# A change to a kernel

A Trainium2 kernel in raw Bass. Each change is traced through the code before it is run; then its result is given, and at the end why.

## The inputs

From the reference program:

~~~python
D_MODEL = 1024
BATCH = 1
SEQ = 512
DEPTH = 1
EPS = 1e-6
D_FF = 4 * D_MODEL
M_HEADS = 4
M_DV = D_MODEL // 8
M_DQK = M_DV // 2
M_CONV = 5
M_CHUNK = 128
A_HEADS = 4
A_NOPE = D_MODEL // 8
A_ROPE = D_MODEL // 16
A_DV = D_MODEL // 8
A_DH = A_NOPE + A_ROPE
Q_LORA = D_MODEL // 4
KV_LORA = D_MODEL // 8
ROPE_THETA = 10000.0
Q_BLOCK = 128
M_QK_W = M_HEADS * M_DQK
M_V_W = M_HEADS * M_DV
N_GATES = 4 * M_HEADS
D_MIX = M_HEADS * M_DV + A_HEADS * A_DV
IN_WIDTHS = (M_QK_W, M_QK_W, M_V_W, M_V_W, N_GATES, Q_LORA, KV_LORA, A_ROPE)
D_IN = M_QK_W * 2 + M_V_W * 2 + N_GATES + Q_LORA + KV_LORA + A_ROPE
MIX_WIDTH = D_MODEL
RET_HEADS = 4
RET_DK = MIX_WIDTH // (2 * RET_HEADS)
RET_DV = MIX_WIDTH // (2 * RET_HEADS)
RET_WIDTH = RET_HEADS * RET_DV
RET_CHUNK = 128
DIFF_HEADS = 4
DIFF_DQK = MIX_WIDTH // (4 * DIFF_HEADS)
DIFF_DV = 2 * DIFF_DQK
DIFF_WIDTH = DIFF_HEADS * DIFF_DV
IN_COLS = sum(IN_SPLITS)
IN_OFFSETS = [int(o) for o in np.cumsum(IN_SPLITS)[:-1]]
def setup_inputs(seed=0):
    out = dict(first_inputs(seed))
    for name, value in second_inputs(seed + 1).items():
        if name != "x":
            out[name + "_2"] = value
    return out
def setup_inputs(seed=0):
    import zlib
    import numpy as np
    out = dict(_drawn_inputs(seed))
    spreads = {}
    factors = {'g_mix_norm': 3.108,
     'conv_b': 23.535,
     'g_mlstm_out': 4.918,
     'g_cq': 8.0,
     'g_ckv': 8.0,
     'g_q': 8.0,
     'g_k': 8.0,
     'norm_mix_g_2': 3.096,
     'diff_subln_g_2': 34.26,
     'norm_ffn_g_2': 22.719,
     'final_norm_g_2': 7.124,
     'g_ffn_norm': 3.625}
    for name, (base, spread) in spreads.items():
        noise = np.random.default_rng([zlib.crc32(name.encode()), seed]).standard_normal(out[name].shape)
        drawn = base * np.exp(spread * noise) if base else spread * noise
        out[name] = __import__('jax').numpy.asarray(drawn.astype(out[name].dtype))
    for name, factor in factors.items():
        out[name] = (out[name] * factor).astype(out[name].dtype)
    return out
~~~

## The kernel

This version passes the check below. Parts that the changes do not touch are left out, as marked.

~~~python
from contextlib import ExitStack
import numpy as np
import concourse.bass as bass
from concourse import mybir
F32 = mybir.dt.float32
BF16 = mybir.dt.bfloat16
U32 = mybir.dt.uint32
I32 = mybir.dt.int32
ALU = mybir.AluOpType
ACT = mybir.ActivationFunctionType
AX = mybir.AxisListType
P = 128
T = 512
NT = T // P
D = 1024
KD = D // P
EPS = 1e-6
H = 4
DQK = 64
DV = 128
NC = T // P
TAPS = 5
A_NOPE, A_ROPE = 128, 64
A_DH = A_NOPE + A_ROPE
Q_LORA, KV_LORA = 256, 128
N_GATES = 16
D_FF = 4096
TAIL = N_GATES + Q_LORA + KV_LORA + A_ROPE
C_CQ, C_CKV, C_KPE = N_GATES, N_GATES + Q_LORA, N_GATES + Q_LORA + KV_LORA
ROWS = 36
RET_DK = 128
DIFF_D = 64
P_HEADS = 8
# ... lines 34 to 37 left out
CW = 512
FF_GROUPS = D_FF // CW
EX_GROUPS = N_KEYS // 4
RING = 4
# ... lines 42 to 60 left out
    at, cols = 0, []
# ... lines 62 to 78 left out
    def did(self, instruction):
        instruction.then_inc(self.sem, 1)
        self.n += 1
    def wait(self):
        self.eng.wait_ge(self.sem, self.n)
def build(nc, ins, out):
    ctx = ExitStack()
    with ctx:
        def sbuf(name, shape, dt=F32):
            return ctx.enter_context(nc.sbuf_tensor(name, shape, dt))
        def sem(name):
            return ctx.enter_context(nc.semaphore(name))
        x_sb = sbuf("x_sb", [P, NT, D])
        consts = sbuf("consts", [P, TABLE.shape[1]])
        ring = sbuf("ring", [P, RING, 4096])
        split = sbuf("split", [P, 2, 2, 4096], BF16)
        arena = sbuf("arena", [P, 20480])
        gains = sbuf("gains", [P, 64])
        small = sbuf("small", [P, 624])
        bcast = sbuf("bcast", [P, 1024])
        u_split = sbuf("u_split", [P, 2, 4096], BF16)
        ps = ctx.enter_context(nc.psum_tensor("ps", [P, 8, 512], F32))
# ... lines 101 to 104 left out
        ident = const("ident")
        iota = const("iota")
        mask = [const("mask_fw"), const("mask_bw")]
        def bank(i):
            return ps[:, i, :]
        def part(base, at, *shape, dt=F32):
            n = 1
            for s in shape:
                n *= s
            words = n if dt is not BF16 else n // 2
            a = base[:, at:at + words]
            if dt is not F32:
                a = a.bitcast(dt)
            if len(shape) > 1:
                names = "abcd"[:len(shape)]
                a = a.rearrange("p (%s) -> p %s" % (" ".join(names), " ".join(names)),
                                **dict(zip(names, shape)))
            return a
# ... lines 123 to 129 left out
        sumsq = small[:, 0:32]
        mean_eps = small[:, 32:64]
        rstd = small[:, 64:96]
        minus_half = small[:, 96:128]
        prev_max = small[:, 128:132]
        dec_rows = small[:, 132:136]
        dec_cols = small[:, 136:168].rearrange("p (a b) -> p a b", a=8)
        den = small[:, 168:176].rearrange("p (a b) -> p a b", a=2)
        den_t = small[:, 176:184].rearrange("p (a b) -> p a b", a=2)
        den_r = small[:, 184:192].rearrange("p (a b) -> p a b", a=2)
        row_max = small[:, 192:224]
        row_nmax = small[:, 224:256]
        row_sum = small[:, 256:288]
# ... lines 143 to 162 stand in the diff
        gate_cols = part(split_words, 5632, 4, NC, ROWS)
        conv_rows = part(split_words, 6208, T)
        state = part(split_words, 6720, 2, 3, 132)
        k_dec = part(split_words, 7512, 2, 3, DQK)
        conv_w = part(split_words, 7896, 4, 8)
        ones = part(split_words, 7936, P)
        qk_sumsq = small[:, 512:544].rearrange("p (t h) -> p t h", t=NT)
# ... lines 170 to 180 stand in the diff
        turns = part(u_room, 128, NT, A_ROPE // 2)
        angle_c = part(u_room, 256, NT, A_ROPE // 2)
# ... lines 183 to 189 stand in the diff
        xT_lo = part(arena, 6144, KD, T, dt=BF16)
        xn = part(arena, 0, NT, D)
        relu = part(arena, 8192, 2, T)
        hid = part(arena, 9216, 2, T)
# ... lines 194 to 197 left out
        rv = part(arena, 12288, NT, H * DV)
        rg = part(arena, 14336, NT, H * DV)
        dqT = part(arena, 16384, H, T)
        dkT = part(arena, 0, H, T)
        dv2 = part(arena, 2048, NT, H, DV)
        y2 = part(u_room, 0, NT, D)
# ... lines 204 to 267 left out
        sums_6 = [bcast[:, 0:512], bcast[:, 512:1024]]
        sums_7 = [small[:, 112:624], arena[:, 15872:16384]]
        split_flat = split[:, :, :, :].rearrange("p s h n -> p (s h n)")
        out_gain = part(arena, 0, D)
# ... lines 272 to 277 stand in the diff
        ring_in = [sem(f"ring_in{i}") for i in range(RING)]
        filled = sem("filled")
        own_v, own_a, own_p = sem("own_v"), sem("own_a"), sem("own_p")
        ssq_done, rstd_done = sem("ssq_done"), sem("rstd_done")
        xn_done, turned, turned_hi, turned_lo = sem("xn_done"), sem("turned"), sem("turned_hi"), sem("turned_lo")
        mm_done, mm_out = sem("mm_done"), sem("mm_out")
# ... lines 284 to 287 left out
        rows_ready, rows_exp, cols_turned, cols_done = sem("rows_ready"), sem("rows_exp"), sem("cols_turned"), sem("cols_done")
        scores_done, decay_in, decay_exp, probs_done = sem("scores_done"), sem("decay_in"), sem("decay_exp"), sem("probs_done")
        kdec_done, kv_done, state_done = sem("kdec_done"), sem("kv_done"), sem("state_done")
        num_done, num_out, inter_done, head_out = sem("num_done"), sem("num_out"), sem("inter_done"), sem("head_out")
# ... lines 292 to 303 left out
        dif_scores, dif_max, dif_exp, dif_probs, dif_turned, dif_out, dif_pv, dif_y = (
            sem(f"dif_{n}") for n in ("scores", "max", "exp", "probs", "turned", "out", "pv", "y"))
# ... lines 306 to 331 left out
        Z_ORDER = (3, 0, 1, 2)
# ... lines 333 to 375 left out
        def v_block(slot, e, c):
            return ring[:, slot, :].rearrange("p (b e d) -> p e b d", b=2, e=2)[:, e, :, c * 512:(c + 1) * 512]
# ... lines 378 to 380 left out
            at = 8192 + c * 4096 + h * 2048
            return split_flat[:, at:at + 2048].rearrange("p (j d) -> p j d", j=4)
        def pair_banks(p):
# ... lines 384 to 390 stand in the diff
            if stage == "out":
                return (0, 1, 4, 5)[k % 4]
            return ((0, 1, 6, 7, 4, 5, 0, 1) if stage == "mix2" else (0, 1, 4, 5, 6, 7, 0, 1))[k]
        def gate_banks(k):
            return ps[:, 2 * (k % 2):2 * (k % 2) + 2, :].rearrange("p b (t n) -> p (b t) n", t=4)
# ... lines 396 to 398 left out
        def _(sp):
            for t in range(NT):
                sp.dma_start(x_sb[:, t, :], ins["x"][0, t * P:(t + 1) * P, :]).then_inc(x_in[t], 16)
            sp.wait_ge(filled, 4)
            sp.dma_start(gains[:, G_MIX:G_MIX + KD], ins["g_mix_norm"][0].rearrange("(p k) -> p k", k=KD)).then_inc(mix_in, 16)
            sp.dma_start(ident, ins["table"][:, 0:P]).then_inc(mix_in, 16)
            sp.dma_start(pos_rows[0:NT, :].bitcast(I32), ins["positions"][0].rearrange("(t p) -> t p", p=P)).then_inc(mix_in, 16)
            w_in = ins["w_in"][0].rearrange("(p k) n -> p k n", k=KD)
            for p, c in enumerate(Z_ORDER):
                n = z_width(c)
                sp.dma_start(ring_chunk(p, n), w_in[:, :, c * CW:c * CW + n]).then_inc(ring_in[p], 16)
                if p == 0:
                    sp.dma_start(consts[:, P:], ins["table"][:, P:]).then_inc(const_in, 16)
                    sp.dma_start(conv_rows[0:TAPS, :], ins["conv_w"][0]).then_inc(small_in, 16)
                    sp.dma_start(conv_rows[TAPS:TAPS + 1, :], ins["conv_b"]).then_inc(small_in, 16)
                    sp.dma_start(gate_bias, ins["b_gates"].to_broadcast([P, 16])).then_inc(small_in, 16)
# ... lines 415 to 429 left out
                    sp.dma_start(rope_gain[:, 0, :], ins["g_q"][0:1, P:A_DH].to_broadcast([P, A_ROPE])).then_inc(small_in, 16)
                    sp.dma_start(rope_gain[:, 1, :], ins["g_k"][0:1, P:A_DH].to_broadcast([P, A_ROPE])).then_inc(small_in, 16)
                    sp.dma_start(lam_in, ins["diff_lambda_2"].to_broadcast([P, 4, DIFF_D])).then_inc(small_in, 16)
            sp.wait_ge(mm_done, 4)
            sp.dma_start(ring[:, 0, 0:1536].rearrange("p (k n) -> p k n", k=2),
                         ins["w_uq"][0].rearrange("(p k) n -> p k n", k=2)).then_inc(ring_in[0], 16)
            sp.dma_start(ring[:, 0, 1536:2560], ins["w_ukv"][0]).then_inc(ring_in[0], 16)
            w_out = ins["w_out"][0].rearrange("(p k) n -> p k n", k=KD)
            def load_out(c):
                sp.dma_start(ring_chunk(5 + c), w_out[:, :, c * CW:(c + 1) * CW]).then_inc(ring_in[1 + c], 16)
            w_ff1 = ins["w_ff1"][0].rearrange("(p k) n -> p k n", k=KD)
            w_ff2 = ins["w_ff2"][0].rearrange("(g p j) n -> g p (j n)", p=P, j=4)
            def load_ff1(g, slot):
# ... lines 443 to 454 stand in the diff
            peer_v = ins["peer_v_2"][0].rearrange("(p j) d -> p (j d)", p=P)
            def pre_load(n):
                if n >= 2:
                    sp.wait_ge(pre_lo, n - 1)
                sp.dma_start(pre_rows[:, n % 2, :], peer_u[:, n * D:(n + 1) * D]).then_inc(pre_in[n % 2], 16)
# ... lines 460 to 466 left out
            def pre_store(n):
                b = n % 2
                sp.wait_ge(pre_across[b], 32 * (n // 2) + 32)
                sp.dma_start(turned_dram[n // 4, :, n % 4 * 2 * D:(n % 4 + 1) * 2 * D],
# ... lines 471 to 503 left out
            def load_rows(table, g, slot):
                sp.dma_start(ring[:, slot, :], table[:, bass.ds(g * (4 * D), 4 * D)]).then_inc(ring_in[slot], 16)
# ... lines 506 to 509 left out
            def load_turned(g):
                for b in range(2):
                    sp.wait_ge(pre_stored[b], 32 * (g + 1))
                sp.dma_start(ring[:, g % RING, :].bitcast(BF16), turned_dram[g, :, :]).then_inc(ring_in[g % RING], 16)
# ... lines 514 to 525 left out
            def turn_rows(half):
                for h in range(2):
                    sp.dma_start_transpose(turned_u[:, h, 2 * half:2 * half + 2, :, :].rearrange("p j k e -> p (j k) e"),
                                           u_split[:, h, half * 2 * D:(half + 1) * 2 * D]).then_inc(u_across[half], 16)
# ... lines 530 to 602 left out
            sp.dma_start(out_gain, ins["final_norm_g_2"].unsqueeze(0).to_broadcast([P, D])).then_inc(out_gain_in, 16)
            for t in range(NT):
                sp.wait_ge(out_ready, t + 1)
                sp.dma_start(out[0, t * P:(t + 1) * P, :], out_rows[:, t, :]).then_inc(out_stored, 16)
            sp.wait_ge(out_stored, 16 * NT)
        @block.gpsimd
        def _(pool):
# ... lines 610 to 616 stand in the diff
            pool.memset(dec_rows, 0.0).then_inc(filled, 1)
            pool.memset(conv_in[:, :, 0:2], 0.0).then_inc(filled, 1)
            pool.memset(conv_in[:, :, T + 2:T + 4], 0.0).then_inc(filled, 1)
            def inverse_rms(n, width, ssq_count, at=0):
# ... lines 621 to 625 left out
            pool.wait_ge(filled, 9)
            for t in range(NT):
                inverse_rms(1, D, t + 1, t)
            pool.wait_ge(ssq_done, 3 * NT)
            own.did(pool.tensor_scalar(mean_eps[:, 16:20], sumsq[:, 16:20], 1.0 / Q_LORA, EPS, ALU.mult, ALU.add))
# ... lines 631 to 634 left out
            for t in range(NT):
                if t >= 2:
                    pool.wait_ge(qk_turned, t - 1)
                pool.tensor_copy(qk_tok[:, t % 2, H:2 * H, A_NOPE:A_DH],
                                 tail[:, t, C_KPE:TAIL].unsqueeze(1).to_broadcast([P, H, A_ROPE])).then_inc(pe_put, 1)
# ... lines 640 to 654 left out
            def split_low(s, s4):
                pool.wait_ge(w_hi, s + 1)
                pool.tensor_tensor(split[:, s4 % 2, 1, :], ring[:, (s4 + 5) % RING, :], split[:, s4 % 2, 0, :], ALU.subtract).then_inc(w_lo, 1)
# ... lines 658 to 691 left out
            def decayed_queries(h):
                if h >= 2:
                    pool.wait_ge(ret_o, h - 1)
                pool.tensor_tensor(ret_q[:, h % 2, :, :], rqT[:, h, :].rearrange("p (c i) -> p c i", c=NC),
                                   const("cross", h=H, i=P)[:, h, :].unsqueeze(1).to_broadcast([P, NC, P]), ALU.mult).then_inc(ret_qx, 1)
            for s in (22, 23, 24):
                split_low_quarters(s)
            pool.wait_ge(mm_out, MM["in2"] + 16)
# ... lines 700 to 732 left out
            def sums(t):
# ... lines 734 to 740 left out
                pool.tensor_tensor(sums_[:, :, 72:80], first[:, :, 8:16], second[:, :, 0:1].to_broadcast([P, P_HEADS, 8]), ALU.add).then_inc(cands, 1)
# ... lines 742 to 800 left out
            for q in range(4):
                cols = slice(q * 1024, (q + 1) * 1024)
                low_done = pool.tensor_tensor(u_split[:, 1, cols], ring[:, 1, cols], u_split[:, 0, cols], ALU.subtract)
            low_done.then_inc(w_lo, 1)
            for t in range(NT):
                inverse_rms(1, D, 73 + t, t)
        @block.scalar
        def _(act):
            own = Steps(act, own_a)
            squares = Steps(act, ssq_done)
            def sum_squares(src, spare, column):
                if squares.n:
                    squares.wait()
# ... lines 814 to 820 stand in the diff
                act.activation(hT[:, k, :], bank(first_bank(k)), ACT.Copy, scale=gains[:, G_MIX + k:G_MIX + k + 1]).then_inc(turned_hi, 1)
            act.wait_ge(angles, 2)
            act.activation(sin_t, angle, ACT.Sin).then_inc(rotary, 1)
            act.activation(cos_t, angle_c, ACT.Sin).then_inc(rotary, 1)
            act.wait_ge(mm_out, 4)
            for t in range(NT):
                sum_squares(tail[:, t, C_CQ:C_CKV], latent_sq, 16 + t)
            for t in range(NT):
# ... lines 829 to 835 stand in the diff
            def row_exp(i):
                r = (inter_row, em_row, w_row)[i]
                act.wait_ge(rows_ready, 2 + i)
                act.activation(r[0:ROWS, :], r[0:ROWS, :], ACT.Exp).then_inc(rows_exp, 1)
            def values_out(t):
                act.wait_ge(qk_put, t + 1)
                for b in range(2):
                    act.activation(v2[:, t, 2 * b:2 * b + 2, :], bank(4 + b).rearrange("p (h n) -> p h n", h=2)[:, :, A_NOPE:],
                                   ACT.Copy).then_inc(v_put, 1)
# ... lines 845 to 859 left out
            act.activation(t_row[0:ROWS, :], t_row[0:ROWS, :], ACT.Ln, bias=1.0).then_inc(f_log, 1)
            z_out(5)
            z_out(6)
            for i, b in enumerate((0, 1, 4)):
                act.wait_ge(turned, TURN["latent"] + i + 1)
                dst, gain = (cqT[:, i, :], G_CQ + i) if i < 2 else (ckvT, G_CKV)
                act.activation(dst, bank(b), ACT.Copy, scale=gains[:, gain:gain + 1]).then_inc(turned_hi, 1)
# ... lines 867 to 869 left out
            for t in range(NT):
# ... lines 871 to 873 left out
                if t == 1:
                    for f in range(2):
                        act.wait_ge(ktok_turned, f + 1)
                        act.activation(k_tok[:, :, f * P:(f + 1) * P], bank(6 + f).rearrange("p (t c) -> p t c", t=NT), ACT.Copy).then_inc(ktok_done, 1)
# ... lines 878 to 884 left out
            act.wait_ge(mm_out, 16)
            act.activation(o1, o1, ACT.Sigmoid).then_inc(o_sig, 1)
# ... lines 887 to 892 left out
            def out_high(c):
                act.wait_ge(ring_in[1 + c], arrived(1 + c, 1))
                act.activation(split[:, c, 0, :], ring[:, 1 + c, :], ACT.Copy).then_inc(w_hi, 1)
            for h in range(H):
                act.wait_ge(decay_in, h + 1)
                act.activation(decay, decay, ACT.Exp).then_inc(decay_exp, 1)
                attend_exp(4 * h)
                attend_exp(4 * h + 1)
                act.wait_ge(num_done, h + 1)
# ... lines 902 to 908 stand in the diff
                act.wait_ge(head_out, h + 1)
                for t in range(NT):
                    if h == H - 1 and t == 2:
                        attend_exp(4 * h + 3)
                    sum_squares(y1[:, t, h * DV:(h + 1) * DV], u_row[:, 0:P], h * NT + t)
# ... lines 914 to 931 left out
            def split_high(s, s4, rounds):
# ... lines 933 to 936 left out
                act.activation(split[:, s4 % 2, 0, :], ring[:, j4, :], ACT.Copy).then_inc(w_hi, 1)
            def turned_high(stage, gain, hi=xT_hi):
                for k in range(KD):
                    act.wait_ge(turned, TURN[stage] + k + 1)
                    act.activation(hi[:, k, :], bank(turn_bank(stage, k)), ACT.Copy, scale=gains[:, gain + k:gain + k + 1]).then_inc(turned_hi, 1)
            turned_high("out", G_Y1)
            split_high(2, 2, 1)
            for t in range(NT):
                act.wait_ge(mm_out, MM["out"] + NT + t + 1)
# ... lines 946 to 951 left out
            def pre_high(n2, b):
# ... lines 953 to 955 left out
                act.activation(pre_split[:, b, 0, :], pre_rows[:, b, :], ACT.Copy).then_inc(pre_hi, 1)
# ... lines 957 to 1000 left out
            def in2_out(n):
                act.wait_ge(mm_done, MM["in2"] + n + 1)
                act.activation(in2_place(*divmod(n, 4)), bank(2 + n % 2), ACT.Silu if n >= 24 else ACT.Copy).then_inc(mm_out, 1)
# ... lines 1004 to 1007 left out
            for i in range(H * NT):
# ... lines 1009 to 1013 left out
                if i == 0:
                    act.wait_ge(mm_out, MM["in2"] + 12)
# ... lines 1016 to 1026 left out
            def decayed_keys(i):
# ... lines 1028 to 1030 left out
                act.activation(ret_k[:, i % 2, :, :], bank(1).rearrange("p (c d) -> p c d", c=NC), ACT.Copy, scale=kdec[:, i:i + 1]).then_inc(ret_kd, 1)
# ... lines 1032 to 1035 left out
            def y2_high(n):
                k = Y2_BLOCKS[n]
                act.wait_ge(turned, TURN["out2"] + n + 1)
                act.activation(y2T[0][k], bank(Y2_BANKS[n]), ACT.Copy, scale=gains[:, G_Y2 + k:G_Y2 + k + 1]).then_inc(turned_hi, 1)
            def keys_across(b):
                act.wait_ge(keys_turned, b + 1)
                act.activation(keysT[:, 4 * b:4 * b + 4, :], bank(4 + b % 2).rearrange("p (g n) -> p g n", g=4), ACT.Copy).then_inc(keys_out, 1)
# ... lines 1043 to 1069 left out
            for t in range(NT):
                act.wait_ge(mm_out, MM["wq"] - NT + t + 1)
# ... lines 1072 to 1076 left out
            for n in range(16):
# ... lines 1078 to 1082 left out
                act.activation(half_q[:, n % 2, :], bank(2 + n % 2), ACT.Copy).then_inc(mm_out, 1)
# ... lines 1084 to 1114 left out
            def half_highs(i):
                slot, rounds = v_place(2 * i)
                act.wait_ge(ring_in[slot], arrived(slot, rounds))
                for c in range(2):
                    if i >= 1:
                        product_summed(act, 2 * i - 1, 5 + c)
                    src = ring[:, slot, :].rearrange("p (j d) -> p j d", j=4)[:, :, c * 512:(c + 1) * 512]
# ... lines 1122 to 1247 left out
            for j in range(4):
# ... lines 1249 to 1251 left out
                act.activation(last_hi[:, j, :], up_bank(j), ACT.Copy).then_inc(whole_hi_done, 1)
# ... lines 1253 to 1256 left out
            act.activation(u_split[:, 0, :], ring[:, slot, :], ACT.Copy).then_inc(w_hi, 1)
# ... lines 1258 to 1261 left out
        def _(pe):
# ... lines 1263 to 1276 left out
            def z_steps(n, first, last):
# ... lines 1278 to 1282 left out
                if n >= 2:
                    pe.wait_ge(mm_out, n - 1)
# ... lines 1285 to 1323 left out
            pe.transpose(bank(6)[:, 0:NT], pos_f[0:NT, :], ident[0:NT, 0:NT]).then_inc(pos_turned, 1)
# ... lines 1325 to 1347 left out
            for t in range(NT):
# ... lines 1349 to 1356 left out
                if t == 3:
# ... lines 1358 to 1366 left out
                    pe.wait_ge(rows_ready, 5)
                    for d in range(2):
                        for h in range(H):
                            r = 32 * d + h
                            mm = pe.matmul(bank(7)[:, 256 + (d * H + h) * NC:256 + (d * H + h + 1) * NC], ident[0:ROWS, r:r + 1].to_broadcast([ROWS, P]),
                                           dec_rows[0:ROWS, :], start=True, stop=True)
# ... lines 1373 to 1378 left out
                    project(t + 1)
            z_steps(15, 6, KD)
            def mlstm_scores(h):
                at = (h % 2) * DQK
# ... lines 1383 to 1405 stand in the diff
                pe.wait_ge(state_done, h + 1)
# ... lines 1407 to 1418 stand in the diff
                        mm = pe.matmul(bank(2 + d)[:, i * 129:(i + 1) * 129], qkT[at:at + DQK, h // 2, c * P:(c + 1) * P],
                                       state[at:at + DQK, d, i, 0:129], start=True, stop=True)
                mm.then_inc(inter_done, 1)
            def attend_score(i):
# ... lines 1423 to 1425 left out
                at = slice(h % 2 * A_ROPE, (h % 2 + 1) * A_ROPE)
# ... lines 1427 to 1429 left out
            def attend_turn(n):
# ... lines 1431 to 1433 left out
                for i in range(NT):
                    mm = pe.transpose(bank(6)[:, i * P:(i + 1) * P], att[:, n % 2, i * P:(i + 1) * P], ident)
# ... lines 1436 to 1500 left out
            def linear_chunk(s, done_before, feature_rows, hi=xT_hi, lo=xT_lo, turning=None, late=None, turned_next=False):
# ... lines 1502 to 1504 left out
                for r in range(4):
                    n = done_before + r
                    pe.wait_ge(mm_out, n - 1)
# ... lines 1508 to 1562 left out
            def in2_matmuls(first, last):
                for m in range(first, last):
                    n, step = divmod(m, 24)
                    c, r = divmod(n, 4)
                    s = S_IN2 + 3 + c
                    if step == 0:
# ... lines 1569 to 1571 left out
                        pe.wait_ge(mm_out, MM["in2"] + 11 + n)
# ... lines 1573 to 1605 left out
            pe.wait_ge(mm_out, MM["in2"] + 12)
# ... lines 1607 to 1628 left out
            def ret_value(h):
# ... lines 1630 to 1634 left out
                for c in range(NC):
                    dst = bank(5)[:, c * P:(c + 1) * P]
# ... lines 1637 to 1776 left out
            def gate_step(n):
# ... lines 1778 to 1780 left out
                for t in range(HB):
                    h, a, b = HB * n // HT % HOTS, (HB * n % HT + t) // 2, t % 2
                    dst = gate_banks(n)[:, t, :]
# ... lines 1784 to 1859 left out
        def _(dve):
# ... lines 1861 to 1896 left out
            dve.wait_ge(mm_out, 4)
            dve.wait_ge(small_in, 16 * SMALLS)
            for d in range(2):
                for kind in range(2):
                    at = (2 * d + kind) * H
                    dve.tensor_tensor(gate_pad[:, :, kind, 32 * d:32 * d + H], tail[:, :, at:at + H],
                                      gate_bias[:, at:at + H].unsqueeze(1).to_broadcast([P, NT, H]), ALU.add).then_inc(gates_padded, 1)
            dve.wait_ge(conv_turned, 1)
            own.did(dve.tensor_copy(conv_w[:, :, 0:6], bank(4)[:, 0:32].rearrange("p (f t) -> p f t", f=4)[:, :, 0:6]))
            R = slice(0, ROWS)
            DIR = (slice(0, H), slice(32, 32 + H))
            dve.wait_ge(rstd_done, 5)
            for t in range(NT):
                dve.tensor_scalar(tail[:, t, C_CQ:C_CKV], tail[:, t, C_CQ:C_CKV], rstd[:, 16 + t:17 + t], None, ALU.mult).then_inc(latent_done, 1)
                dve.tensor_scalar(tail[:, t, C_CKV:C_KPE], tail[:, t, C_CKV:C_KPE], rstd[:, 20 + t:21 + t], None, ALU.mult).then_inc(latent_done, 1)
# ... lines 1912 to 1916 left out
            for f in range(4):
                dve.wait_ge(mm_out, 5 + f)
                own.did(dve.tensor_scalar(qkT[:, f, :], conv_in[:, f, 0:T], conv_w[:, f, 0:1], conv_w[:, f, 5:6], ALU.mult, ALU.add))
                for i in range(1, TAPS):
                    own.wait()
                    step = dve.scalar_tensor_tensor(qkT[:, f, :], conv_in[:, f, i:i + T], conv_w[:, f, i:i + 1], qkT[:, f, :], ALU.mult, ALU.add)
                    if i < TAPS - 1:
                        own.did(step)
                    else:
                        step.then_inc(conv_done, 1)
# ... lines 1927 to 1956 left out
            def exponents():
                dve.tensor_scalar(negm_row[R, :], m_row[R, :], -1.0, None, ALU.mult).then_inc(rows_ready, 1)
                for c in range(NC):
                    s = slice(c * P, (c + 1) * P)
                    step = dve.tensor_scalar(inter_row[R, s], m_row[R, s], -1.0, prev_max[R, c:c + 1], ALU.mult, ALU.add)
                    if c < NC - 1:
                        own.did(step)
                    else:
                        step.then_inc(rows_ready, 1)
                dve.wait_ge(rows_ready, 1)
                dve.tensor_tensor(em_row[R, :], negm_row[R, :], b_row[R, :], ALU.subtract).then_inc(rows_ready, 1)
            def key_exponents():
                own.did(dve.memset(w_row[R, :], 0.0))
                own.wait()
                for d in range(2):
                    for c in range(NC):
                        s = slice(c * P, (c + 1) * P)
                        last = c * P + (P - 1 if d == 0 else 0)
                        step = dve.tensor_scalar(w_row[DIR[d], s], c_row[DIR[d], s], m_row[DIR[d], last:last + 1], None, ALU.subtract)
                        if (d, c) != (1, NC - 1):
                            own.did(step)
                        else:
                            step.then_inc(rows_ready, 1)
            def decays():
                dve.wait_ge(rows_exp, 1)
                own.did(dve.tensor_copy(dec_rows[DIR[0], :], inter_row[DIR[0], P - 1:T:P]))
                dve.tensor_copy(dec_rows[DIR[1], :], inter_row[DIR[1], 0:T:P]).then_inc(rows_ready, 1)
            for t in range(NT):
# ... lines 1985 to 2023 left out
                dve.tensor_tensor(rot[:, :, half:], rot[:, :, half:], rot_t, ALU.add).then_inc(qk_rotated, 1)
                if t == 3:
# ... lines 2026 to 2028 left out
                    dve.tensor_scalar(gate_cols[:, 1, :, :], bank(6)[:, w:2 * w].rearrange("p (c r) -> p c r", c=NC), DQK ** -0.5, None, ALU.mult).then_inc(cols_done, 1)
# ... lines 2030 to 2040 left out
            def attend(i):
# ... lines 2042 to 2052 left out
                if i >= 2:
# ... lines 2054 to 2058 left out
                    dve.tensor_scalar(y1[:, q, 512 + h * DV:512 + (h + 1) * DV], bank(7)[:, 0:DV],
                                      row_inv[:, n:n + 1], None, ALU.mult).then_inc(att_norm, 1)
            def head_rows(h):
                dve.wait_ge(rstd_done, 6 + h)
                v = slice(h * DV, (h + 1) * DV)
                for t in range(NT):
                    dve.scalar_tensor_tensor(y1[:, t, v], y1[:, t, v], rstd[:, h * NT + t:h * NT + t + 1], o1[:, t, v],
                                             ALU.mult, ALU.mult).then_inc(y_ready, 1)
            for h in range(H):
                at = (h % 2) * DQK
                dirs = (h, 32 + h)
                if h >= 1:
                    dve.wait_ge(kv_done, h)
                for d in range(2):
                    for i in range(3):
# ... lines 2074 to 2083 stand in the diff
                dve.wait_ge(kv_done, h + 1)
                if h >= 1:
                    dve.wait_ge(inter_done, h)
                for i in range(3):
                    for d in range(2):
                        j = i if d == 0 else 2 - i
                        src = bank(4 + d)[at:at + DQK, j * 129:(j + 1) * 129]
                        dst = state[at:at + DQK, d, j, 0:129]
                        if i == 0:
                            step = dve.tensor_copy(dst, src)
                        else:
                            before = j - 1 if d == 0 else j + 1
                            chunk = j if d == 0 else j + 1
                            step = dve.scalar_tensor_tensor(dst, state[at:at + DQK, d, before, 0:129],
                                                            dec_cols[at:at + DQK, d * H + h, chunk:chunk + 1], src, ALU.mult, ALU.add)
                        if (i, d) == (2, 1):
                            step.then_inc(state_done, 1)
                        else:
                            own.did(step)
# ... lines 2103 to 2108 stand in the diff
                attend(4 * h + 1)
# ... lines 2110 to 2117 stand in the diff
                    inter = bank(2 + d)[:, 0:387].rearrange("p (i v) -> p i v", i=3)
                    col = gate_cols[:, 1, :, dirs[d]]
                    own.did(dve.tensor_tensor(den_t[:, d, first:first + 3], inter[:, :, P], col[:, first:first + 3], ALU.mult))
                    for i in range(3):
                        c = i + first
                        step = dve.scalar_tensor_tensor(num[:, d, c, :], inter[:, i, 0:P], gate_cols[:, 1, c, dirs[d]:dirs[d] + 1],
                                                        num[:, d, c, :], ALU.mult, ALU.add)
                        if (d, i) == (1, 2):
                            step.then_inc(head_read, 1)
                        else:
                            own.did(step)
# ... lines 2129 to 2131 left out
                for d in range(2):
                    first = 1 - d
                    own.did(dve.tensor_tensor(den[:, d, first:first + 3], den[:, d, first:first + 3], den_t[:, d, first:first + 3], ALU.add))
# ... lines 2135 to 2145 left out
                for c in range(NC):
                    step = dve.scalar_tensor_tensor(y1[:, c, h * DV:(h + 1) * DV], num[:, 1, c, :], den_r[:, 1, c:c + 1],
                                                    y1[:, c, h * DV:(h + 1) * DV], ALU.mult, ALU.add)
                step.then_inc(head_out, 1)
# ... lines 2150 to 2160 left out
            def add_linear(done_before, rstd_count, banks=(2, 3) * 4):
                for n in range(8):
                    c, t = divmod(n, NT)
                    dve.wait_ge(mm_done, done_before + n + 1)
                    dst = x_sb[:, t, c * CW:(c + 1) * CW]
                    dve.tensor_tensor(dst, bank(banks[n]), dst, ALU.add).then_inc(mm_out, 1)
# ... lines 2167 to 2169 left out
            def norm_row(rstd_count, t):
                dve.wait_ge(rstd_done, rstd_count + t)
                dve.tensor_scalar(xn[:, t, :], x_sb[:, t, :], rstd[:, t:t + 1], None, ALU.mult).then_inc(xn_done, 1)
# ... lines 2173 to 2184 left out
            def ff_accumulate(g, rstd_count=None):
                for b in range(8):
# ... lines 2187 to 2190 left out
                    dst = x_sb[:, t, c * 512:(c + 1) * 512]
                    dve.tensor_tensor(dst, bank(4 + b % 2), dst, ALU.add).then_inc(ff_add, 1)
# ... lines 2193 to 2210 left out
            for n in range(12):
                dve.wait_ge(mm_done, MM["in2"] + n + 1)
                src, dst = bank(2 + n % 2), in2_place(*divmod(n, 4))
                if n < 4:
                    dve.tensor_scalar(dst, src, DIFF_D ** -0.5, None, ALU.mult).then_inc(mm_out, 1)
                else:
                    dve.tensor_copy(dst, src).then_inc(mm_out, 1)
# ... lines 2218 to 2223 left out
            def decayed_scores(i):
# ... lines 2225 to 2227 left out
                dve.tensor_tensor(ret_in[:, i % 2, :, :], bank(0).rearrange("p (c i) -> p c i", c=NC),
                                  intra[:, i, :].unsqueeze(1).to_broadcast([P, NC, P]), ALU.mult).then_inc(ret_a, 1)
            def ret_rows(h):
                dve.wait_ge(ret_o, h + 1)
                dve.tensor_copy(y2[:, :, h * DV:(h + 1) * DV], bank(5).rearrange("p (t v) -> p t v", t=NT)).then_inc(ret_y, 1)
# ... lines 2233 to 2253 left out
            for i in range(H * NT + 3):
# ... lines 2255 to 2271 left out
                if i >= 3:
# ... lines 2273 to 2275 left out
                    dve.tensor_copy(y2[:, q, 512 + h * DV:512 + (h + 1) * DV], bank(7)[:, 0:DV]).then_inc(dif_y, 1)
# ... lines 2277 to 2294 left out
            def gated_row(h, t):
                dve.wait_ge(rstd_done, 19 + h)
                dve.wait_ge(mm_out, MM["in2"] + 25 + t)
# ... lines 2298 to 2334 left out
            def top16(values, best, index, rest, groups, wait_for, signal):
# ... lines 2336 to 2346 left out
                for g in range(groups):
                    step = dve.max_index(index(g)[:, 8:16], best(g)[:, 8:16], rest(g))
# ... lines 2349 to 2384 left out
            for t in range(NT):
# ... lines 2386 to 2391 left out
                for match, pick in ((match0, pick_1), (match1, pick_2)):
                    step = dve.tensor_reduce(pick[:, t, :].rearrange("p (h k) -> p h k", h=P_HEADS), match, AX.X, ALU.add)
# ... lines 2394 to 2429 left out
            def add_whole(s, n):
                c, t = divmod(n, 4)
                dve.wait_ge(ex_b, outputs(s) + n + 2)
                dst = x_sb[:, t, c * 512:(c + 1) * 512]
                dve.tensor_tensor(dst, down_bank(outputs(s) + n), dst, ALU.add).then_inc(ex_add, 1)
            def add_part(s, n, first_bank):
                i, r = divmod(n, 2)
                dve.wait_ge(ex_b, outputs(s) + (n + 2))
                dst = (sums_1[r], sums_5[r], x_sb[:, r, 0:512], sums_7[r], x_sb[:, r, 512:1024], sums_6[r], x_sb[:, 2 + r, 0:512])[i]
                src = down_bank(first_bank + n)
# ... lines 2440 to 2535 left out
            def add_one(s, n):
# ... lines 2537 to 2543 left out
                dst = x_sb[:, t, c * 512:(c + 1) * 512]
# ... lines 2545 to 2571 left out
~~~

## The check

Each version is built for the chip and then run in the instruction-level simulator with its race detector on. The run must end, and the outputs must be finite and agree with the reference within bounds. A version can fail by a data race, a semaphore race, a deadlock, NaN or inf, wrong values, a read of memory that it has not written, or a refusal by the build. The simulator fills memory that was never written with NaN and refuses most reads of bytes that still belong to an earlier tile. The race detector takes semaphore waits and drains, with what follows from them, as order. Queue order serves between TensorE's matmuls and transposes, except in the row-tile case below; on another engine it does not order a compute instruction's write after an earlier compute instruction's read, whatever the distance. It also counts as data races, when nothing orders them, two engines on one PSUM bank and 32-partition quadrant, reads included; two matmuls from different row tiles of one tiling mode into one bank and quadrant; and two Pool instructions in which different Q7 cores both read or both write the same 16 partitions, the cores being counted from each operand's start partition. A wait on an engine's compute instruction covers its earlier compute instructions. Most reads of SBUF or PSUM bytes last written under another tensor's name are refused, padding included.

## Change 1, to the kernel above

~~~diff
--- before.py
+++ after.py
@@ -143,20 +143,20 @@
         row_inv = small[:, 288:320]
         lam = small[:, 320:328]
         pos = small[:, 328:332]
-        one_col = small[:, 332:333]
         pos_rows = small[:, 336:464]
         hT = part(arena, 0, KD, T)
         y1 = part(arena, 0, NT, D)
         conv_in = part(arena, 4096, 4, T + 4)
+        spread_max = part(ring[:, 2, :], 0, 2, H, T)
         qkT = part(arena, 6160, 4, T)
-        v1 = part(arena, 8208, NT, H * DV)
-        o1 = part(arena, 10256, NT, H * DV)
-        k_tok = part(arena, 12304, NT, H * DQK)
-        tail = part(arena, 13328, NT, TAIL)
-        xn1 = part(arena, 15184, NT, D)
-        decay = part(arena, 15184, 2, NC * P)
-        probs = part(arena, 16208, 2, NC, P)
-        num = part(arena, 17232, 2, NC, DV)
+        v1 = part(arena, 8208, NT, H, DV + 1)
+        o1 = part(arena, 10272, NT, H * DV)
+        k_tok = part(arena, 12320, NT, H * DQK)
+        tail = part(arena, 13344, NT, TAIL)
+        xn1 = part(arena, 15200, NT, D)
+        decay = part(arena, 15200, 2, NC * P)
+        probs = part(arena, 16224, 2, NC, P)
+        num = part(arena, 17248, 2, NC, DV)
         rows = [part(split_words, 512 * i, T) for i in range(10)]
         lf_row, b_row, c_row, m_row, t_row, inter_row, em_row, w_row, negm_row, u_row = rows
         gate_pad = part(split_words, 5120, NT, 2, 64)
@@ -170,11 +170,11 @@
         qk_rstd = small[:, 544:576].rearrange("p (t h) -> p t h", t=NT)
         qk_mean = small[:, 576:608].rearrange("p (t h) -> p t h", t=NT)
         u_room = u_split[:, :, :].rearrange("p h n -> p (h n)").bitcast(F32)
-        cqT = part(arena, 15184, 2, T)
-        ckvT = part(arena, 16208, T)
-        rot = part(arena, 16720, 2 * H, A_ROPE)
-        rot_t = part(arena, 17232, 2 * H, A_ROPE // 2)
-        latent_sq = part(arena, 17488, Q_LORA)
+        cqT = part(arena, 15200, 2, T)
+        ckvT = part(arena, 16224, T)
+        rot = part(arena, 16736, 2 * H, A_ROPE)
+        rot_t = part(arena, 17248, 2 * H, A_ROPE // 2)
+        latent_sq = part(arena, 17504, Q_LORA)
         qk_tok = part(ring[:, 1, :], 0, 2, 2 * H, A_DH)
         qk_sq = part(ring[:, 0, :], 2560, 2 * H, A_DH)
         angle = part(u_room, 0, NT, A_ROPE // 2)
@@ -183,7 +183,7 @@
         pos_f = part(u_room, 384, P)
         nopeT = part(u_room, 0, 2 * H, T)
         ropeT = part(arena, 4096, H, T)
-        v2 = part(arena, 18256, NT, H, DV)
+        v2 = part(arena, 18272, NT, H, DV)
         att = part(ring[:, 0, :], 0, 2, T)
         attT = part(ring[:, 0, :], 1024, 2, T)
         xT_hi = part(arena, 4096, KD, T, dt=BF16)
@@ -272,6 +272,7 @@
         out_rows = part(arena, 4096, NT, D)
         gelu_dram = nc.dram_tensor("early_activations", (P, EARLY, 4, T), F32, kind="Internal").ap()
         turned_dram = nc.dram_tensor("turned_table", (PRE, P, 8 * D), BF16, kind="Internal").ap()
+        maxima_dram = nc.dram_tensor("head_maxima", (2 * H, T), F32, kind="Internal").ap()
         gate_dram = nc.dram_tensor("gate_matrix", (P, T // TB, N_KEYS, TB), F32, kind="Internal").ap()
         x_in = [sem(f"x_in{t}") for t in range(NT)]
         const_in, small_in, mix_in = sem("const_in"), sem("small_in"), sem("mix_in")
@@ -384,7 +385,7 @@
             return ps[:, (6, 4)[p]:(6, 4)[p] + 2, :].rearrange("p b (h t) -> p b h t", h=2)
         def z_place(n):
             p, r = divmod(n, 4)
-            return (conv_in[:, r, 2:T + 2], v1[:, r, :], o1[:, r, :], tail[:, r, :])[Z_ORDER[p]]
+            return (conv_in[:, r, 2:T + 2], v1[:, r, :, 0:DV], o1[:, r, :], tail[:, r, :])[Z_ORDER[p]]
         def first_bank(k):
             return (2, 3, 0, 1, 4, 5, 6, 7)[k]
         def turn_bank(stage, k):
@@ -443,12 +444,20 @@
                 sp.dma_start(ring_chunk(slot), w_ff1[:, :, bass.ds(g * CW, CW)]).then_inc(ring_in[slot], 16)
             def load_ff2(g, slot):
                 sp.dma_start(ring[:, slot, :], w_ff2[bass.ds(g, 1)].rearrange("g p n -> (g p) n")).then_inc(ring_in[slot], 16)
+            sp.wait_ge(rows_ready, 1)
+            for d in range(2):
+                sp.dma_start(maxima_dram[d * H:(d + 1) * H, :], negm_row[32 * d:32 * d + H, :]).then_inc(const_in, 16)
             sp.wait_ge(mm_done, 12)
-            load_out(1)
+            sp.wait_ge(const_in, 48)
+            for d in range(2):
+                sp.dma_start(spread_max[:, d, :, :].rearrange("p h t -> p (h t)"),
+                             maxima_dram[d * H:(d + 1) * H, :].rearrange("h t -> (h t)").unsqueeze(0).to_broadcast([P, H * T])).then_inc(const_in, 16)
             sp.wait_ge(mm_done, 16)
             load_ff1(0, 3)
             sp.wait_ge(qk_turned, NT)
             load_out(0)
+            sp.wait_ge(decay_in, H)
+            load_out(1)
             sp.wait_ge(att_pv, H * NT)
             load_ff1(1, 0)
             peer_u = ins["peer_u_2"][0].rearrange("(p j) d -> p (j d)", p=P)
@@ -610,7 +619,7 @@
             own = Steps(pool, own_p)
             pool.memset(minus_half, -0.5).then_inc(filled, 1)
             pool.memset(ones, 1.0).then_inc(filled, 1)
-            pool.memset(one_col, 1.0).then_inc(filled, 1)
+            pool.memset(v1[:, :, :, DV:DV + 1], 1.0).then_inc(filled, 1)
             pool.memset(gains[:, :], 1.0).then_inc(filled, 1)
             pool.memset(gate_pad, 0.0).then_inc(filled, 1)
             pool.memset(prev_max, 0.0).then_inc(filled, 1)
@@ -814,7 +823,7 @@
                 squares.did(act.activation(spare, src, ACT.Square, accum_out=sumsq[:, column:column + 1]))
             for t in range(NT):
                 act.wait_ge(x_in[t], 16)
-                sum_squares(x_sb[:, t, :], v1[:, 0:2, :].rearrange("p a b -> p (a b)"), t)
+                sum_squares(x_sb[:, t, :], o1[:, 0:2, :].rearrange("p a b -> p (a b)"), t)
             act.wait_ge(mix_in, 48)
             for k in range(KD):
                 act.wait_ge(turned, k + 1)
@@ -829,7 +838,10 @@
                 sum_squares(tail[:, t, C_CKV:C_KPE], latent_sq[:, 0:KV_LORA], 20 + t)
             def z_out(n):
                 act.wait_ge(mm_done, n + 1)
-                act.activation(z_place(n), bank(2 + n % 2), ACT.Copy).then_inc(mm_out, 1)
+                src = bank(2 + n % 2)
+                if Z_ORDER[n // 4] == 1:
+                    src = src.rearrange("p (h v) -> p h v", h=H)
+                act.activation(z_place(n), src, ACT.Copy).then_inc(mm_out, 1)
             def conv_silu(f):
                 act.wait_ge(conv_done, f + 1)
                 act.activation(qkT[:, f, :], qkT[:, f, :], ACT.Silu).then_inc(qk_done, 1)
@@ -902,7 +914,10 @@
                 if h >= 1:
                     act.wait_ge(head_out, h)
                 for d in range(2):
-                    act.activation(num[:, d, :, :], bank(4 + d).rearrange("p (c v) -> p c v", c=NC), ACT.Copy).then_inc(num_out, 1)
+                    act.activation(num[:, d, 0:NC - 1, :], bank(4 + d)[:, 0:387].rearrange("p (c v) -> p c v", c=NC - 1)[:, :, 0:DV],
+                                   ACT.Copy).then_inc(num_out, 1)
+                act.activation(num[:, :, NC - 1, :], bank(0)[:, 0:258].rearrange("p (d v) -> p d v", d=2)[:, :, 0:DV],
+                               ACT.Copy).then_inc(num_out, 1)
                 attend_exp(4 * h + 2)
                 if h < H - 1:
                     attend_exp(4 * h + 3)
@@ -1383,23 +1398,16 @@
                 for c in range(NC):
                     mm = pe.matmul(bank(0)[:, c * P:(c + 1) * P], qkT[at:at + DQK, 2 + h // 2, c * P:(c + 1) * P],
                                    qkT[at:at + DQK, h // 2, c * P:(c + 1) * P], start=True, stop=True)
-                for d in range(2):
-                    r = 32 * d + h
-                    if h == 0:
-                        pe.wait_ge(mm_out, 15 + d)
-                    mm = pe.matmul(bank(2 + d), ident[0:ROWS, r:r + 1].to_broadcast([ROWS, P]), negm_row[0:ROWS, :], start=True, stop=True)
                 mm.then_inc(scores_done, 1)
             def head_update(h):
                 at = (h % 2) * DQK
                 pe.wait_ge(kdec_done, h + 1)
                 if h >= 1:
-                    pe.wait_ge(num_out, 2 * h)
+                    pe.wait_ge(num_out, 3 * h)
                 for d in range(2):
                     for i in range(3):
                         c = i + d
-                        pe.matmul(bank(4 + d)[at:at + DQK, i * 129:i * 129 + P], k_dec[:, d, i, :], v1[:, c, h * DV:(h + 1) * DV],
-                                  start=True, stop=True)
-                        mm = pe.matmul(bank(4 + d)[at:at + DQK, i * 129 + P:i * 129 + 129], k_dec[:, d, i, :], one_col,
+                        mm = pe.matmul(bank(4 + d)[at:at + DQK, i * 129:(i + 1) * 129], k_dec[:, d, i, :], v1[:, c, h, :],
                                        start=True, stop=True)
                 mm.then_inc(kv_done, 1)
             def head_values(h):
@@ -1407,12 +1415,13 @@
                 pe.wait_ge(probs_done, 2 * h + 2)
                 for d in range(2):
                     for c in range(NC):
-                        pe.matmul(bank(4 + d)[:, c * P:(c + 1) * P], probs[:, d, c, :], v1[:, c, h * DV:(h + 1) * DV],
-                                  start=True, stop=True)
-                        mm = pe.matmul(bank(0)[:, d * NC + c:d * NC + c + 1], probs[:, d, c, :], one_col, start=True, stop=True)
+                        dst, at = (bank(4 + d), c) if c < NC - 1 else (bank(0), d)
+                        mm = pe.matmul(dst[:, at * 129:(at + 1) * 129], probs[:, d, c, :], v1[:, c, h, :], start=True, stop=True)
                 mm.then_inc(num_done, 1)
             def head_inter(h):
                 at = (h % 2) * DQK
+                if h == 0:
+                    pe.wait_ge(mm_out, 16)
                 for d in range(2):
                     for i in range(3):
                         c = i + 1 - d
@@ -2074,10 +2083,11 @@
                         step = dve.tensor_scalar(k_dec[:, d, i, :], k_tok[:, i + d, h * DQK:(h + 1) * DQK],
                                                  gate_cols[:, 3, i + d, dirs[d]:dirs[d] + 1], None, ALU.mult)
                 step.then_inc(kdec_done, 1)
-                dve.wait_ge(scores_done, h + 1)
+                if h == 0:
+                    dve.wait_ge(const_in, 80)
                 for d in range(2):
                     for c in range(NC):
-                        step = dve.scalar_tensor_tensor(decay[:, d, c * P:(c + 1) * P], bank(2 + d)[:, c * P:(c + 1) * P],
+                        step = dve.scalar_tensor_tensor(decay[:, d, c * P:(c + 1) * P], spread_max[:, d, h, c * P:(c + 1) * P],
                                                         gate_cols[:, 0, c, dirs[d]:dirs[d] + 1], mask[d], ALU.add, ALU.add)
                 step.then_inc(decay_in, 1)
                 attend(4 * h)
@@ -2103,6 +2113,7 @@
                     if i < 2:
                         own.wait()
                 dve.wait_ge(decay_exp, h + 1)
+                dve.wait_ge(scores_done, h + 1)
                 for d in range(2):
                     dve.scalar_tensor_tensor(probs[:, d, :, :].rearrange("p c t -> p (c t)"), bank(0), DQK ** -0.5, decay[:, d, :],
                                              ALU.mult, ALU.mult).then_inc(probs_done, 1)
@@ -2110,8 +2121,9 @@
                 if h >= 1:
                     head_rows(h - 1)
                 dve.wait_ge(num_done, h + 1)
-                own.did(dve.tensor_copy(den, bank(0)[:, 0:8].rearrange("p (a b) -> p a b", a=2)))
-                dve.wait_ge(num_out, 2 * h + 2)
+                dve.wait_ge(num_out, 3 * h + 3)
+                own.did(dve.tensor_copy(den[:, :, 0:NC - 1], ps[:, 4:6, 0:387].rearrange("p a (c v) -> p a c v", c=NC - 1)[:, :, :, DV]))
+                own.did(dve.tensor_copy(den[:, :, NC - 1], bank(0)[:, 0:258].rearrange("p (d v) -> p d v", d=2)[:, :, DV]))
                 dve.wait_ge(inter_done, h + 1)
                 for d in range(2):
                     first = 1 - d
~~~

### Trace

1. The diff, hunk by hunk.
- Allocations: `one_col` goes. `spread_max` is new, in ring slot 2, 2·4·512 = 4096 words. `v1` becomes [NT, H, 129]. `o1`, `k_tok`, `tail`, `xn1`, `decay`, `probs` and `num` move up 16 words.
- `cqT`, `ckvT`, `rot`, `rot_t`, `latent_sq` and `v2` move up 16 words.
- `maxima_dram` is new, shape (8, 512).
- `z_place` for v writes `v1[:, r, :, 0:DV]`.
- SP: two stores of `negm_row` and two broadcast loads into `spread_max`, all on `const_in`. `load_out(1)` moves behind `decay_in >= H`.
- Pool: the memset of ones goes to `v1[..., DV]`.
- ACT: the first scratch for the squares becomes `o1`. `z_out` reshapes its source. `num` is copied in three instructions from banks 4, 5 and 0.
- PE: the negm matmuls into banks 2 and 3 go, together with their `mm_out` wait. `head_update` and `head_values` use 129-wide matmuls. `head_inter` gains a wait on `mm_out` at 16.
- DVE: `decay` reads `spread_max`. The `scores_done` wait moves to just before `probs`. `den` is read after `num_out >= 3h+3`.

2. Arena layout, in words.
- `v1` runs 8208 + 2064 = 10272, `o1` to 12320, `k_tok` to 13344, `tail` (4·464 = 1856) to 15200.
- `decay` runs to 16224, `probs` to 17248, `num` to 18272, and `v2` to 20320. `xn1` ends at 19296. All are within 20480.
- Every tensor from `o1` up shifts by the same 16, so their mutual aliasing is unchanged. All views are slices of `arena`, so no tensor name changes.

3. Ones column. The memset stays third among the `filled` increments, so the counts 4 and 9 hold.
- Does the first squares pass overwrite the ones? Its scratch moved to `o1`, and `z_out` writes only columns 0:128 of each head, so the ones survive.
- Is the memset ordered before PE reads it? Pool has `pool.wait_ge(filled, 9)` before `inverse_rms`, and SP has `sp.wait_ge(filled, 4)` before the `mix_in` loads. ACT waits `mix_in` at 48 before writing `hT`, which the z matmuls consume.
- The `o1` scratch writes are separated from the later `z_out` by `squares.wait()` in the later `sum_squares` calls.

4. The count on `const_in`. The table load makes it 16. The two stores bring 48, and the two broadcasts bring 80. This agrees with `sp.wait_ge(const_in, 48)` and `dve.wait_ge(const_in, 80)`.
- At 48: only three DMAs have been issued, since the broadcasts come after this wait. The value 48 therefore means all three have landed.
- At 80: this is the final total, which leaves no ambiguity.
- Can the stores' increments meet an older wait at 16? The Trainium skill, "DMA: Bandwidth & Descriptors", warns that two DMAs in flight on one semaphore can fill each other's count. The stores are issued after `rows_ready >= 1`, which follows the gate rows, `mm_out >= 4` and the convolution on DVE. The lines that wait on `const_in` at 16 are left out, so the printed code shows no such wait to be unordered.

5. The stores. `sp.wait_ge(rows_ready, 1)` is met by the first increment, `tensor_scalar(negm_row[R, :], m_row[R, :], -1.0, ...)`. DVE's own `dve.wait_ge(rows_ready, 1)` uses the same value for the same purpose. Rows 0:4 and 32:36 lie inside R = 0:36, so they are written. The printed lines do not rewrite `negm_row`. Later reuse of `split` follows `decay_in >= 1`, hence `const_in >= 80`, hence the stores.

6. Ring slot 2, write after read. With `Z_ORDER = (3, 0, 1, 2)`, slot 2 holds chunk 1, which is read by z steps n = 8..11. `sp.wait_ge(mm_done, 12)` precedes the broadcasts. This is the same wait that guarded `load_out(1)`, whose target `ring_chunk(6)` is slot 6 % 4 = 2, matching `ring_in[2]` and `out_high(1)`.
- The last read of `spread_max` is the decay of h = 3, whose final step makes `decay_in` 4. `sp.wait_ge(decay_in, H)` then releases `load_out(1)`.
- The broadcasts do not increment `ring_in[2]`, so `arrived(2, 1)` keeps its meaning.

7. Can the new SP waits form a cycle? SP order is `rows_ready 1`, `mm_done 12`, `const_in 48`, broadcasts, `mm_done 16`, `load_ff1(0, 3)`, `qk_turned 4`, `load_out(0)`, `decay_in 4`, `load_out(1)`, `att_pv 16`.
- `rows_ready 1` needs only loads issued earlier, including `w_uq`.
- `decay_in 4` needs DVE in head 3, which needs ACT through `attend_exp(4 * h + 2)` of head 2 and PE through head 2.
- `out_high` is defined before the head loop, and its calls are left out. A call `out_high(1)` on ACT before `attend_exp(4 * h + 2)` of head 2 would stop everything. It writes `split[:, 1, 0, :]`, words 4096..6144, which hold `u_row` and `gate_cols`. ACT uses `u_row` through h = 3 and DVE reads `gate_cols` in head 3, so the call cannot sit earlier than that. No cycle follows.

8. Decay values. The old matmul broadcast `negm_row[32d+h, :]` to all partitions. `maxima_dram[d*H+h]` is that row, and the flattening `(h t)` matches `spread_max[:, d, h, :]`. All SBUF inputs start at partition 0.
- The dropped `scores_done` wait leaves the `decay` write needing order after the reads of the prior head. ACT's Exp is covered by `decay_exp`. DVE's `probs` reads are covered through `num_done`, which follows `probs_done >= 2h+2` on PE.
- For h = 0, `decay` aliases `cqT`. Its PE readers, the projections, raise `proj_done`, which DVE waited on in the t loop. Those waits are partly left out.

9. PSUM, head_values.
- Chunks 0..2 go to bank 4+d at columns 0, 129 and 258, ending at 387 of 512. Chunk 3 goes to bank 0 at 0:129 and 129:258.
- Each matmul is single with `start=True`. By the Trainium skill, "PSUM — Partial Sum Buffer", that clears bits and not data, so neighbouring results stay.
- Bank 0 is overwritten only after `probs_done >= 2h+2`.
- ACT now reads bank 0 and DVE now reads banks 4 and 5. `dve.wait_ge(num_out, 3 * h + 3)` puts all three ACT copies first: 3 at h = 0, 12 at h = 3.

10. Are the DVE `den` reads ordered before the next PE writes?
- `head_update(h+1)` waits `num_out >= 3(h+1)` and `kdec_done >= h+2`. That increment is on a DVE instruction later than the `den` copies, and a wait covers earlier instructions, so banks 4 and 5 are safe.
- Bank 0 and `mlstm_scores(h+1)`: the old `den` read of bank 0 and the `inter` reads of banks 2 and 3 needed a guard on DVE progress. `head_read` comes after the `den` copies, which come after ACT's read. The call site with that wait is left out.
- After h = 3, the next users of banks 4 and 5 are left out. `head_out` and `y_ready` follow the `den` copies.

11. Banks 2 and 3 at h = 0. The removed waits on `mm_out` at 15 and 16 are replaced by `pe.wait_ge(mm_out, 16)` in `head_inter`, the first writer left. For h ≥ 1, `state_done >= h+1` follows the prior head's `inter` reads. The same `state_done` order puts `head_values` after the state reads of banks 4 and 5. `v1` was complete at `mm_out` 12, and `k_tok` or `kdec_done` gating follows on DVE. The exact line is left out, though PE's z step 15 waits `mm_out >= 14`, which covers it.

12. Weighing. Counts, offsets and banks agree throughout, and no fault is certain. The riskiest new access is ACT and DVE sharing banks 0, 4 and 5, closed by `dve.wait_ge(num_out, 3 * h + 3)`. The shared `const_in` is the remaining exposure. The forecast is a pass.

Verdict before the run: it passes the check (chance of passing: 66 in 100).

### Result

The version passed the check. It also gave the right result on a Trainium2 chip.

## Why change 1 passed

A near version failed with a data race:

~~~text
PsumBankConflict: PSUM bank conflict (core 0): Activation READ(ps) and the earlier DVE READ(ps) both use PSUM bank 4, partitions 0-31, and nothing orders them: the earlier instruction is DVE instruction #192 and engine Activation is only synchronized with DVE instructions through #190.
Prior Instruction I-14971 : DVE TensorCopy wait:S[num_done]>=1 out=[dt.float32@small_set+168:[[624, 128], [4, 2], [1, 3]]] in=[dt.float32@ps_set+2176:[[4096, 128], [512, 2], [129, 3]]]  update:S[own_v]++1
[cut]
~~~

From that version to this one:

~~~diff
--- before.py
+++ after.py
@@ -2122,7 +2122,7 @@
                     head_rows(h - 1)
                 dve.wait_ge(num_done, h + 1)
+                dve.wait_ge(num_out, 3 * h + 3)
                 own.did(dve.tensor_copy(den[:, :, 0:NC - 1], ps[:, 4:6, 0:387].rearrange("p a (c v) -> p a c v", c=NC - 1)[:, :, :, DV]))
                 own.did(dve.tensor_copy(den[:, :, NC - 1], bank(0)[:, 0:258].rearrange("p (d v) -> p d v", d=2)[:, :, DV]))
-                dve.wait_ge(num_out, 3 * h + 3)
                 dve.wait_ge(inter_done, h + 1)
                 for d in range(2):
~~~

The change folds the denominator into the value matmul through the ones column of `v1`, so `num` and `den` now come out of the same PSUM banks. Chunks 0..2 sit in banks 4 and 5 at columns 0:387, and chunk 3 sits in bank 0 at 0:258. ScalarE copies the 128 value columns in three instructions per head, and VectorE copies column `DV`. Before the change the two engines read different banks here: ScalarE banks 4 and 5, VectorE bank 0.

The deciding rule is in the Trainium skill, "PSUM — Partial Sum Buffer": two engines on one bank and quadrant collide, reads against reads and disjoint columns included. The message agrees with it. `num_done` releases both readers together and does not order them against each other. `dve.wait_ge(num_out, 3 * h + 3)`, placed before both `den` copies, holds VectorE until all three ScalarE copies have finished.

The near version has that wait after the copies. Its message names I-14971, a DVE TensorCopy waiting only on `num_done`>=1. It reads `ps_set+2176` = 4·512 + 128, which is bank 4, column 128, with steps 512 and 129: the first `den` copy of head 0. The ScalarE read of bank 4 is likely the `num` copy for d = 0; its line is cut.

The trace in hindsight. One clause of step 2 is too broad: `rv`, `rg`, `dqT` and the arena half of `sums_7` also lie above the start of `o1` and keep their offsets, so not every tensor there shifts by 16; the pass shows no harm from it. Step 9 decided the case: it saw that ScalarE and VectorE now share banks 0, 4 and 5, and closed the risk with `dve.wait_ge(num_out, 3 * h + 3)`, the line the near version moves. Steps 4, 7, 8, 10 and 11 rested partly on left-out lines: the older `const_in` waits at 16, the `out_high` calls, the `cqT` readers, the guard on `mlstm_scores(h+1)`, and the VectorE line that gates `k_dec` on `k_tok`. The pass settles, for the check, that these hold no flagged race, semaphore fault or deadlock.

To carry over. When a change packs two results into one PSUM bank and different engines read them out, check that one reader waits on the other's full completion count before its first read. A shared wait on the matmul does not order the two readers.
